# A change to a kernel

A Trainium2 kernel in raw Bass. Each change is traced through the code before it is run; then its result is given, and at the end why.

## The inputs

From the reference program:

~~~python
D_MODEL = 2048
BATCH = 1
SEQ = 256
DEPTH = 1
HEAD_DIM = 128
ATTN_Q_HEADS = 8
ATTN_KV_HEADS = 2
ATTN_GROUP = ATTN_Q_HEADS // ATTN_KV_HEADS
WINDOW = 128
ATTN_BLOCK = 128
ROPE_THETA = 10000.0
RET_HEADS = 8
RET_QK_DIM = 128
RET_V_DIM = 256
RET_CHUNK = 128
PEER_HEADS = 8
PEER_N_KEYS = 128
PEER_N_EXPERTS = PEER_N_KEYS * PEER_N_KEYS
PEER_TOPK = 16
PEER_KEY_DIM = 256
PEER_HALF_DIM = PEER_KEY_DIM // 2
PEER_TOKEN_BLOCK = 128
NORM_EPS = 1e-6
ATTN_Q_W = ATTN_Q_HEADS * HEAD_DIM
ATTN_KV_W = ATTN_KV_HEADS * HEAD_DIM
RET_QK_W = RET_HEADS * RET_QK_DIM
RET_V_W = RET_HEADS * RET_V_DIM
IN_WIDTHS = (ATTN_Q_W, ATTN_KV_W, ATTN_KV_W, RET_QK_W, RET_QK_W, RET_V_W, RET_V_W, D_MODEL, D_MODEL)
IN_WIDTH = ATTN_Q_W + 2 * ATTN_KV_W + 2 * RET_QK_W + 2 * RET_V_W + 2 * D_MODEL
D_MIX = D_MODEL
ATT_HEADS = (D_MIX // 2) // HEAD_DIM
D_ATT = ATT_HEADS * HEAD_DIM
D_RNN = D_MIX - D_ATT
RNN_BLOCKS = 8
RNN_BLOCK = D_RNN // RNN_BLOCKS
CONV_WIDTH = 4
LRU_C = 8.0
def setup_inputs(seed=0):
    out = dict(first_inputs(seed))
    for name, value in second_inputs(seed + 1).items():
        if name != "x":
            out[name + "_2"] = value
    return out
def setup_inputs(seed=0):
    import zlib
    import numpy as np
    out = dict(_drawn_inputs(seed))
    spreads = {}
    factors = {'attn_sinks': 3.276,
     'mix_norm_2': 3.021,
     'b_forget_2': 3.424,
     'q_norm_2': 8.0,
     'k_norm_2': 4.865,
     'b_rec_gate_2': 21.521,
     'b_in_gate_2': 8.0,
     'ple_norm_2': 64.0,
     'ffn_norm_2': 6.499}
    for name, (base, spread) in spreads.items():
        noise = np.random.default_rng([zlib.crc32(name.encode()), seed]).standard_normal(out[name].shape)
        drawn = base * np.exp(spread * noise) if base else spread * noise
        out[name] = __import__('jax').numpy.asarray(drawn.astype(out[name].dtype))
    for name, factor in factors.items():
        out[name] = (out[name] * factor).astype(out[name].dtype)
    return out
~~~

## The kernel

This version passes the check below. Parts that the changes do not touch are left out, as marked.

~~~python
import concourse.bass as bass
from concourse import mybir
from contextlib import ExitStack
P = 128
D = 2048
T2 = 2
KC = D // P
CH = 512
SLOTS = 4
UNIT = 4096
HEADS = 8
HD = 128
EXPERTS = 32
# ... lines 14 to 20 stand in the diff
EPS = 1e-6
NEG = -1e30
LOWEST = -3e38
# ... lines 24 to 54 left out
def places_of_units():
    places, landed, earlier, signals = [], [], [], [0] * SLOTS
# ... lines 57 to 68 left out
def rows_of_up():
    rows, seen = [], {}
    for n in range(PICKS):
# ... lines 72 to 74 left out
        earlier, count = seen.get(b, (None, 0))
        rows.append((b, earlier, count + 1))
        seen[b] = (n, count + 1)
# ... lines 78 to 89 left out
BY_PE = [n for n in range(PICKS) if n % 4 != 3]
PE_COUNT = [sum(m < n for m in BY_PE) for n in range(PICKS + 1)]
# ... lines 92 to 98 stand in the diff
    CONST_AT[_name] = (CONST_W, CONST_W + _width)
    CONST_W += _width
# ... lines 101 to 103 left out
    after = {3: [("rope", 0)], 4: [("x1",)], 5: [("rope", 1)], 6: [("tr", QA, QA, 1024)], 7: [("tr", KA, KA, 256)],
             9: [("S", 0), ("S", 1)], 11: [("T", 0), ("T", 1)], 12: [("V", 0), ("V", 1)], 13: [("rope", 2)],
             14: [("rope", 3)], 16: [("tr", QR, QR, 1024)], 18: [("tr", KR, KR, 1024)], 20: [("gains",)]}
# ... lines 107 to 109 left out
def steps_beside_picks():
    pe, act, dve = {}, {}, {}
    def put(table, tick, *step):
        table.setdefault(tick, []).append(step)
# ... lines 114 to 125 left out
    at = x + 4
    last = []
# ... lines 128 to 180 left out
    at = y + 4
# ... lines 182 to 187 left out
        at = max(at + len(units) * 0.55, x + 2)
# ... lines 189 to 216 left out
    for t in range(T2):
# ... lines 218 to 288 left out
        else:
            a = max(y, r - 1, x[9] - 2)
            for g in range(2):
# ... lines 292 to 295 left out
                put(dve, a + g, "P", n)
                put(pe, a + g + 1, "T", n)
# ... lines 298 to 303 stand in the diff
            put(act, y + 2 * hop, "squares3", t, c)
            if t == 1:
# ... lines 306 to 311 left out
        if t == 0:
# ... lines 313 to 315 left out
            put(pe, y + 5, "route", 0, range(KC))
# ... lines 317 to 321 left out
def two_blocks(nc, A, consts, out):
    f32, u32 = mybir.dt.float32, mybir.dt.uint32
    ALU, ACT, AX = mybir.AluOpType, mybir.ActivationFunctionType, mybir.AxisListType.X
    AFTER1 = steps_of_first_block()
    BESIDE_PE, BESIDE_ACT, BESIDE_DVE, FIFTH, TICKS = steps_beside_picks()
    ds = bass.ds
    ctx = ExitStack()
    with ctx:
        def sb(name, shape, dt=f32):
            return ctx.enter_context(nc.sbuf_tensor(name, shape, dt))
        def sem(name):
            return ctx.enter_context(nc.semaphore(name))
        H = sb("H", [P, T2, D])
        XT = sb("XT", [P, T2, D])
        XS = sb("XS", [P, T2, D])
        W = sb("W", [P, SLOTS, UNIT])
        big = sb("big", [P, 19456])
# ... lines 339 to 346 left out
        GP = sb("GP", [P, KC])
        idx_all = big[:, 18432:18688].bitcast(u32).rearrange("p (t n) -> p t n", t=2)
        gate_all = big[:, 18688:18944].rearrange("p (t n) -> p t n", t=2)
        def const(name):
            return C[:, CONST_AT[name][0]:CONST_AT[name][1]]
        ident = const("ident")
        eps, iota = const("eps"), const("iota64")
# ... lines 354 to 368 left out
        S = [big[:, at:at + 2048].rearrange("p (b n) -> p b n", b=16) for at in (2048, 9728)]
# ... lines 370 to 398 left out
        PT1 = big[:, 17408:18432].rearrange("p (t c) -> p t c", t=2)
        SM1 = big[:, 16384:17408].rearrange("p (n h k) -> p n h k", n=2, h=4)
# ... lines 401 to 409 stand in the diff
        SIL = big[:, 6464:6720]
        HS = big[:, 6720:7744].rearrange("p (b n) -> p b n", b=2)
        HIDT = HS[:, :, 0:256].rearrange("p b (f s) -> p b f s", f=2)
# ... lines 413 to 420 stand in the diff
        COMB = CW[:, :, 0:EXPERTS]
        now_rank = big[:, 10504:10512].rearrange("p (t e) -> p t e", t=2)
# ... lines 423 to 435 stand in the diff
        mx, nmx, rs, es, rden = (small[:, 8 + 4 * j:12 + 4 * j] for j in range(5))
        STATS = small[:, 32:128].rearrange("p (g s) -> p g s", g=16)
# ... lines 438 to 453 left out
        RL = big[:, 14880:14960].rearrange("p (t e) -> p t e", t=2)
        final_rstd = small[:, 28:30]
        ML = small[:, 112:176].rearrange("p (t e) -> p t e", t=2)
        TOPV = small[:, 176:208].rearrange("p (t g e) -> p t g e", t=2, g=2)
        TOPU = small[:, 208:240].bitcast(u32).rearrange("p (t g e) -> p t g e", t=2, g=2)
        TOPF = small[:, 240:272].rearrange("p (t g e) -> p t g e", t=2, g=2)
        GEXP = small[:, 272:280].rearrange("p (t g) -> p t g", t=2)
        RSC = small[:, 280:296].rearrange("p (t g) -> p t g", t=2)
        HOT32 = small[:, 448:512].rearrange("p (t e) -> p t e", t=2)
        bank = [ctx.enter_context(nc.psum_tensor(f"bank{i}", [P, CH], f32)) for i in range(8)]
# ... lines 464 to 470 left out
        rms_ready, xs_ready, x_turned = sem("rms_ready"), sem("xs_ready"), sem("x_turned")
# ... lines 472 to 478 left out
        probs_turned, probs_kept, attended, attn_kept = (
            sem(n) for n in ("probs_turned", "probs_kept", "attended", "attn_kept"))
# ... lines 481 to 500 left out
        peer_done, fin_rms, x2_ready = sem("peer_done"), sem("fin_rms"), sem("x2_ready")
# ... lines 502 to 505 left out
        out2_added, turned3, kept3, logits_ready = (
            sem(n) for n in ("out2_added", "turned3", "kept3", "logits_ready"))
# ... lines 508 to 512 left out
        hsq_ready, hrms_ready, qk_ready = sem("hsq_ready"), sem("hrms_ready"), sem("qk_ready")
        routed, route_in, route_exp, comb_ready = (
# ... lines 515 to 522 stand in the diff
        gu_loaded = [sem(f"gu_loaded{s}") for s in range(SLOTS)]
# ... lines 524 to 543 left out
        def half_slot(half, e):
# ... lines 545 to 552 stand in the diff
            b = n % DOWN_ROWS
            return W[:, 2 + b // 2, (b % 2) * D:(b % 2 + 1) * D]
        def up_row(n):
            b = UP_ROWS[n][0]
            return (W[:, 3, D:2 * D], XS[:, 0, :], XS[:, 1, :], XT[:, 0, :], XT[:, 1, :])[b]
# ... lines 558 to 598 left out
        def _(sp):
# ... lines 600 to 606 left out
            def source(key):
# ... lines 608 to 620 left out
                if w is not None:
                    n, ks = columns(key), depth(key)
# ... lines 623 to 643 left out
            sp.dma_start(C[:, 0:P], consts[:, 0:P]).then_inc(ident_loaded, 16)
            sp.dma_start(gains_raw[0:16, 0, :], A["attn_norm"].rearrange("o (k p) -> (o k) p", p=P)).then_inc(first_gain_loaded, 16)
            x = A["x"][0].rearrange("(t p) n -> p t n", p=P)
            for half in range(2):
                sp.dma_start(H[:, 0, half * 1024:(half + 1) * 1024], x[:, 0, half * 1024:(half + 1) * 1024]).then_inc(x_loaded[half], 16)
            load(0)
            load(1)
            sp.dma_start(C[:, P:], consts[:, P:CONST_W]).then_inc(c_loaded, 16)
            for i in range(2, 4):
                load(i)
            sp.dma_start(H[:, 1, :], x[:, 1, :]).then_inc(x_loaded[2], 16)
# ... lines 655 to 661 left out
            sp.dma_start(HN[0], A["ffn_norm"].to_broadcast([P, D])).then_inc(grow_loaded, 16)
# ... lines 663 to 665 left out
            sp.dma_start(HN[1], A["ffn_norm"].to_broadcast([P, D])).then_inc(grow_loaded, 16)
# ... lines 667 to 672 left out
            sp.dma_start(GROW, A["final_norm"].unsqueeze(0).to_broadcast([P, D])).then_inc(grow_loaded, 16)
            for i in range(INDEX["in2", 0, 0, 4], INDEX["in2", 1, 1, 0]):
                load(i)
# ... lines 676 to 684 stand in the diff
            def load_half(half, e, expert):
                to = half_of(half, e)
                loaded = gu_loaded[half_slot(half, e)]
                run = slice(half * D, (half + 1) * D)
                sp.dma_start(to[:, 0:1, :], wg[:, expert, run]).then_inc(loaded, 16)
                sp.dma_start(to[:, 1:2, :], wu[:, expert, run]).then_inc(loaded, 16)
            def load_down(e, chunks):
                sp.dma_start(WD[:, e, :, :], wd[:, chunks, :]).then_inc(dn_loaded[e], 16)
            for half in range(2):
                for e in range(2):
                    sp.wait_ge(w_used, UG - 3 + 2 * half + e)
                    load_half(half, e, slice(e, e + 1))
            sp.dma_start(PIN, A["p_2"][0, 0].rearrange("(t p) n -> p t n", p=P)).then_inc(ple_loaded, 16)
            sp.wait_ge(rounds_ready, 1)
            n_rounds = sp.value_load(rounds[0:1, 0:1], min_val=1, max_val=MAX_ROUNDS)
            sp.sem_inc(gu_used, 4)
            sp.sem_inc(dn_used, 1)
# ... lines 702 to 727 left out
            for n in range(4):
                sp.wait_ge(out_ready, n + 1)
                sp.dma_start(out_t[:, :, CH * n:CH * (n + 1)], H[:, :, CH * n:CH * (n + 1)]).then_inc(out_stored, 16)
            sp.wait_ge(out_stored, 64)
        @block.gpsimd
        def _(pool):
# ... lines 734 to 744 left out
            pool.dma_start(rowc[:, 0:8], A["attn_sinks"].to_broadcast([P, 8])).then_inc(rows_loaded, 16)
            pool.dma_start(rowc[:, 8:16], A["b_forget_2"].to_broadcast([P, 8])).then_inc(rows_loaded, 16)
            pool.dma_start(rowc[:, 16:144], A["q_norm_2"].to_broadcast([P, P])).then_inc(rows_loaded, 16)
            pool.dma_start(rowc[:, 144:272], A["k_norm_2"].to_broadcast([P, P])).then_inc(rows_loaded, 16)
# ... lines 749 to 751 left out
            pool.dma_start(GP[:, :], A["ffn_norm_2"].rearrange("o (p k) -> p (o k)", p=P)).then_inc(late_rows, 16)
# ... lines 753 to 757 left out
            for n in range(PICKS):
# ... lines 759 to 763 left out
                pool.sem_inc(gathers, 1)
# ... lines 765 to 770 left out
                elif b >= 3:
# ... lines 772 to 777 stand in the diff
                pool.wait_ge(begin_ready, r + 1)
                pool.sem_inc(windows, 1)
                with pool.Fori(0, PAIRS // 2) as i:
# ... lines 781 to 796 stand in the diff
            turns = 0
            def xt(k, t):
                return XT[:, t, k * P:(k + 1) * P]
            def turn_raw():
                for k in range(KC):
                    if k >= 4:
                        pe.wait_ge(xt_dve if k % 2 else xt_act, 4 + (k - 4) // 2 + 1)
                    for t in range(T2):
                        last = pe.transpose(bank[4 + k % 4][:, t * P:(t + 1) * P], H[:, t, k * P:(k + 1) * P], ident)
                    last.then_inc(x_turned, 1)
            def turn_x(t, c):
                turn_four(bank[4 + c], H[:, t, c * CH:(c + 1) * CH]).then_inc(x_turned, 1)
# ... lines 809 to 819 left out
            def unit(key, out, lhs, first, last):
                i = INDEX[key]
                pe.wait_ge(w_loaded[SLOT[i]], LANDED[i])
                ks = depth(key)
# ... lines 824 to 958 left out
            def in1_unit(g, j):
                at, width = IN1[g]
                ks = depth(("in1", 1, g, j))
# ... lines 962 to 1020 left out
            def scores(n):
                nonlocal scored_so_far
                buf, cq, ck, _, _, _ = att(n)
# ... lines 1024 to 1064 left out
            def values(n):
                buf, _, _, cv, _, pt = att(n)
# ... lines 1067 to 1266 left out
            def forget_sums(t):
                pe.wait_ge(sp_done, t + 1)
                pe.wait_ge(gates_ready, 16 * t + 16)
                tri = const("tri")
# ... lines 1271 to 1274 left out
                pe.matmul(bank[3][0:8, 0:P], LF[:, t, :], tri[:, 0:P], start=t == 0, stop=True).then_inc(cum_done, 1)
# ... lines 1276 to 1289 left out
            def turn3(t, c):
                pe.wait_ge(out2_added, 4 * t + c + 1)
                if t == 0:
                    pe.wait_ge(attn_kept, 6)
                    pe.wait_ge(out2_added, 4)
                elif c < 2:
                    pe.wait_ge(scores_ready, 8)
# ... lines 1297 to 1302 stand in the diff
                    if n == P:
                        pe.wait_ge(s_kept, nth(1, 3) + 1)
# ... lines 1305 to 1313 left out
                for kind, *what in BESIDE_PE.get(n, ()):
# ... lines 1315 to 1362 left out
                    elif kind == "route":
                        t, ks = what
                        pe.wait_ge(kept3, 4 * t + ks[-1] // 4 + 1)
# ... lines 1366 to 1393 stand in the diff
                pe.wait_ge(y_dve if n % 2 else y_act, y)
                for t in range(T2):
                    pe.wait_ge(scat_added, added_at + t)
                    pe.matmul(bank[t][:, :], SELT[:, buf, t * P:(t + 1) * P], YS[:, n * CH:(n + 1) * CH],
                              start=True, stop=True).then_inc(scat_mm, 1)
            with pe.Fori(0, n_rounds) as r:
                with pe.Fori(0, PAIRS // 2) as i:
                    for p in range(2):
                        y, added_at = r * (2 * PAIRS) + i * 4 + (2 * p + 1), r * (8 * PAIRS) + i * 16 + (8 * p + 7)
                        pe.wait_ge(window_ready, r * PAIRS + i * 2 + (p + 1))
                        pe.wait_ge(hid_ready, r * PAIRS + i * 2 + (p + 1))
                        for half in range(2):
                            for e in range(2):
                                pe.wait_ge(gu_loaded[half_slot(half, e)], r * (32 * PAIRS) + i * 64 + 32 * (p + 1))
                            for k in range(8):
                                for e in range(2):
                                    lo, hi = e * CAP, (e + 1) * CAP
# ... lines 1411 to 1466 left out
        def _(act):
# ... lines 1468 to 1556 left out
            def keep_scaled(t):
                act.wait_ge(inverted, norm_count(3, t))
                if t == 0:
                    act.wait_ge(late_rows, 4 * 16)
                    act.wait_ge(peer_done, 1)
                act.activation(XS[:, t, :].rearrange("p (k d) -> p k d", k=KC), H[:, t, :].rearrange("p (d k) -> p k d", k=KC),
                               ACT.Copy, scale=rstd[:, t:t + 1]).then_inc(xs_ready, 1)
            def keep_attended(n):
                buf, cq, _, _, _, _ = att(n)
# ... lines 1566 to 1674 left out
            def keep_in2(t, c):
# ... lines 1676 to 1683 left out
                act.activation(P2[:, t, at:at + CH], bank[c % 2][:, :], ACT.Gelu_apprx_tanh if name == "rg" else ACT.Copy,
                               scale=rstd[:, t:t + 1]).then_inc(in2_kept, 1)
            _, choice_exps = steps_of_choice()
            for n in range(TICKS):
                if n < PICKS:
# ... lines 1689 to 1697 left out
                    weigh_it = act.activation(wts[:, j:j + 1], acts[:, j:j + 1], ACT.Copy,
                                              scale=gate_all[:, n // P, n % P:n % P + 1])
# ... lines 1700 to 1708 left out
                for kind, *what in BESIDE_ACT.get(n, ()):
# ... lines 1710 to 1741 left out
                    elif kind == "soft":
                        act.wait_ge(sp_in, what[0] + 1)
                        act.activation(SPZ, SPA, ACT.Exp, scale=-1.0).then_inc(sp_exp, 1)
                    elif kind == "turn_rx":
                        t, j = what
                        act.wait_ge(rx_turned, 2 * t + j + 1)
                        act.activation(RX[:, 4 * j:4 * j + 4, 4:RXP], bank[3 - j][:, :].rearrange("p (b s) -> p b s", b=4),
                                       ACT.Copy).then_inc(rx_kept, 1)
# ... lines 1750 to 1755 left out
                    elif kind == "sums":
                        t = what[0]
                        act.wait_ge(cum_done, t + 1)
                        act.activation(CT[0:8, t * P:(t + 1) * P], bank[3][0:8, 0:P], ACT.Copy).then_inc(cum_kept, 1)
                    elif kind == "lru1":
# ... lines 1761 to 1767 left out
                        for b in range(8):
                            act.activation(RGATE[:, b, :], RGATE[:, b, :], ACT.Tanh,
                                           scale=lru_pos[:, b:b + 1]).then_inc(decay_ready, 1)
# ... lines 1771 to 1774 left out
                    elif kind == "qk":
                        t, w = what
                        act.wait_ge(hsq_ready, 2 * t + w + 1)
                        act.activation(hrms[:, t, :], hrms[:, t, :], ACT.Sqrt, scale=1.0 / HD, bias=eps).then_inc(hrms_ready, 1)
                    elif kind == "turn_qk":
                        t, w = what
                        for j in range(2):
                            at = w * 1024 + j * CH
                            act.wait_ge(qk_turned, 4 * t + 2 * w + j + 1)
                            act.activation(P2[:, t, at:at + CH], bank[2 + j][:, :], ACT.Copy).then_inc(qk_kept, 1)
# ... lines 1785 to 1790 left out
                    elif kind == "squares3":
                        t, c = what
                        square_parts(out2_added, 4 * t + c + 1, t, c, XC.rearrange("p b s -> p (b s)")[:, 0:CH], squares)
# ... lines 1794 to 1796 left out
                    elif kind == "root3":
# ... lines 1798 to 1810 stand in the diff
                with act.Fori(0, PAIRS // 2) as i:
                    for p in range(2):
# ... lines 1813 to 1815 left out
                        act.activation(HS[:, p, :], bank[3][:, :], ACT.Copy).then_inc(selt_kept, 1)
                        for n in (0, 2):
                            act.wait_ge(y_mm, r * (3 * PAIRS) + i * 6 + (3 * p + n + 1))
                            act.activation(YS[:, n * CH:(n + 1) * CH], bank[4 + n][:, :], ACT.Copy).then_inc(y_act, 1)
            keep_norm(4)
            act.wait_ge(turned, 2 * TURNS + 1)
            act.activation(PINT[:, :, 0:256], bank[4][:, :].rearrange("p (t s) -> p t s", t=2), ACT.Copy).then_inc(turn_kept, 1)
            root_mean_square(moe_done, 1, rms_ready)
            act.wait_ge(rstd_ready, 3)
            for n in range(4):
# ... lines 1826 to 1828 left out
                for t in range(T2):
                    act.activation(XSf[:, (2 * (n % 2) + t) * CH:(2 * (n % 2) + t + 1) * CH],
                                   bank[2 * (n % 2) + t][:, :], ACT.Sigmoid, scale=rstd[:, t:t + 1]).then_inc(set_free, 1)
        @block.vector
        def _(dve):
            TT, TS, STT = dve.tensor_tensor, dve.tensor_scalar, dve.scalar_tensor_tensor
# ... lines 1835 to 1842 left out
            def invert(norm, t):
                dve.wait_ge(root_ready, norm_count(norm, t))
                dve.reciprocal(rstd[:, t:t + 1], rms[:, t:t + 1]).then_inc(inverted, 1)
            def keep_x(t, c):
                dve.wait_ge(x_turned, 4 * t + c + 1)
                scale_four(XT[:, t, c * CH:(c + 1) * CH], bank[4 + c], 0, c).then_inc(xt_dve, 1)
            def first_rstd(t):
                dve.wait_ge(rms_ready, t + 1)
                dve.reciprocal(rstd[:, t:t + 1], rms[:, t:t + 1]).then_inc(rstd_ready, 1)
# ... lines 1852 to 2042 left out
            def choose(g):
                t, h0, heads = GROUPS[g]
                blocks = [(h, q) for h in range(heads) for q in range(2)]
                some = slice(0, heads)
# ... lines 2047 to 2091 left out
                places = iota[:, 0:16].unsqueeze(1).unsqueeze(1).to_broadcast([P, heads, 16, 16])
# ... lines 2093 to 2177 left out
            def convolve(t):
# ... lines 2179 to 2195 left out
                dve.sem_inc(conv_ready, 1)
            def lru1(t):
# ... lines 2198 to 2202 left out
                STT(TMP[t], TMP[t], 1.0, RGATE, ALU.add, ALU.mult).then_inc(gap_ready, 1)
# ... lines 2204 to 2218 left out
            def qk1(t, w):
# ... lines 2220 to 2224 left out
                dve.tensor_reduce(hrms[:, t, :], sq.rearrange("p (h d) -> p h d", d=HD), AX, ALU.add).then_inc(hsq_ready, 1)
            def qk2(t, w):
# ... lines 2227 to 2229 left out
                if w == 0:
                    TS(hrstd[:, t, :], hrstd[:, t, :], HD ** -0.5, None, ALU.mult)
                    dve.drain()
                x = P2[:, t, w * 1024:(w + 1) * 1024].rearrange("p (h d) -> p h d", d=HD)
# ... lines 2234 to 2239 stand in the diff
            choices, _ = steps_of_choice()
            for n in range(TICKS):
                if n < PICKS:
# ... lines 2243 to 2249 left out
                    dve.tensor_tensor_reduce(out=down_row(n), in0=down_row(n), in1=HN[n // P], scale=1.0, scalar=0.0,
# ... lines 2251 to 2256 left out
                for kind, *what in BESIDE_DVE.get(n, ()):
# ... lines 2258 to 2277 left out
                    elif kind == "sum":
                        keep_sum(*what)
                        if what[0] == 1:
                            dve.wait_ge(added_rows, 8)
                            dve.sem_inc(peer_done, 1)
                    elif kind == "final":
                        final_norm(*what)
                    elif kind == "rstd2":
# ... lines 2286 to 2289 left out
                        TT(rstd[:, t:t + 1], rstd[:, t:t + 1], final_rstd[:, t:t + 1], ALU.mult).then_inc(inverted, 1)
                    elif kind == "turn2":
                        t, c = what
                        dve.wait_ge(turned2, 4 * t + c + 1)
                        scale_four(XT[:, t, c * CH:(c + 1) * CH], bank[c], 2, c).then_inc(kept2, 1)
# ... lines 2295 to 2322 left out
                    elif kind == "out2":
                        t, c = what
                        dve.wait_ge(w_used, INDEX[("out2", 1, c, 0) if t else ("out2", 0, c // 2, 3)] + 1)
                        h = H[:, t, c * CH:(c + 1) * CH]
                        TT(h, out2_out(t, c)[:, :], h, ALU.add).then_inc(out2_added, 1)
                    elif kind == "turn3":
                        t, c = what
                        dve.wait_ge(turned3, 4 * t + c + 1)
                        scale_four(XT[:, t, c * CH:(c + 1) * CH], turn3_out(t, c), 3, c).then_inc(kept3, 1)
                    elif kind == "sum3":
                        sum_parts(1, what[0], sums_ready)
                    elif kind == "rstd3":
                        invert(3, what[0])
# ... lines 2336 to 2418 stand in the diff
            dve.drain()
            dve.reciprocal(RSC[:, :, 1:3], RSC[:, :, 1:3])
            dve.drain()
            TT(RSC[:, :, 2:3], RSC[:, :, 2:3], RSC[:, :, 1:2], ALU.mult)
            dve.drain()
            TT(RSC[:, :, 3:4], RSC[:, :, 2:3], RSC[:, :, 0:1], ALU.mult)
            dve.drain()
            for t in range(T2):
                TS(COMB[:, t, :], iota[:, 0:EXPERTS], TOPF[:, t, 1, 0:1], RSC[:, t, 2:3], ALU.is_equal, ALU.mult)
# ... lines 2428 to 2441 stand in the diff
            def add_rows(at):
                for n in range(4):
                    for t in range(T2):
                        dve.wait_ge(scat_mm, at + (2 * n + t + 1))
                        h = H[:, t, n * CH:(n + 1) * CH]
                        TT(h, bank[t][:, :], h, ALU.add).then_inc(scat_added, 1)
            with dve.Fori(0, n_rounds) as r:
                select(0, RANK, CW, 0)
                with dve.Fori(0, PAIRS // 2) as i:
                    dve.tensor_copy(now_rank, RANK[:, :, ds(i * 4 + 2, 4)])
                    dve.tensor_copy(now_cw, CW[:, :, ds(i * 4 + 2, 4)])
                    dve.drain()
                    for p in range(2):
# ... lines 2455 to 2458 left out
                        for n in (1, 3):
                            if n == 1:
                                dve.wait_ge(y_mm, r * (3 * PAIRS) + i * 6 + (3 * p + 2))
                            else:
# ... lines 2463 to 2470 stand in the diff
                dve.sem_inc(begin_ready, 1)
            add_rows(n_rounds * (8 * PAIRS))
            dve.drain()
            dve.sem_inc(moe_done, 1)
            scale_turned(4)
            dve.wait_ge(rms_ready, 3)
            dve.reciprocal(rstd, rms).then_inc(rstd_ready, 1)
            for n in range(4):
# ... lines 2479 to 2481 left out
                for t in range(T2):
                    TT(x[:, t, :], x[:, t, :], bank[4 + 2 * (n % 2) + t][:, :], ALU.mult)
                dve.drain()
                h = H[:, :, n * CH:(n + 1) * CH]
# ... lines 2486 to 2490 left out
    def put(name, value):
        a, b = CONST_AT[name]
        c[:, a:b] = value
# ... lines 2494 to 2521 left out
def kernel(**inputs):
# ... lines 2523 to 2532 left out
    consts = nc.dram_tensor("consts", (P, CONST_W + PACKED), mybir.dt.float32, kind="ExternalInput").ap()
# ... lines 2534 to 2537 left out
~~~

## The check

Each version is built for the chip and then run in the instruction-level simulator with its race detector on. The run must end, and the outputs must be finite and agree with the reference within bounds. A version can fail by a data race, a semaphore race, a deadlock, NaN or inf, wrong values, a read of memory that it has not written, or a refusal by the build. The simulator fills memory that was never written with NaN and refuses most reads of bytes that still belong to an earlier tile.

## Change 1, to the kernel above

~~~diff
--- before.py
+++ after.py
@@ -14,7 +14,8 @@
 DE = 256
 CAP = 64
 PAIRS = EXPERTS // 2
-MAX_ROUNDS = 2 * P // CAP
+CAPT = CAP // T2
+MAX_ROUNDS = P // CAPT
 TOPK = 16
 BATCH = 2 * TOPK
 PICKS = T2 * P
@@ -92,7 +93,7 @@
 DVE_COUNT = [sum(m < n for m in BY_DVE) for n in range(PICKS + 1)]
 CONST_AT = {}
 CONST_W = 0
-PACKED = 512
+PACKED = 2 * P
 for _name, _width in (("ident", 128), ("cos", 128), ("sin", 128), ("wmask", 256), ("cmask", 256),
                       ("decay", 1024), ("qdecay", 8), ("kdecay", 8), ("tri", 256), ("sel", 1024),
                       ("iota64", 64), ("eps", 1)):
@@ -298,6 +299,9 @@
                 put(act, a + g + 1, "T", n)
                 put(pe, a + g + 2, "V", n)
                 put(act, a + g + 2, "V", n)
+            put(dve, a + 4, "experts", 0)
+            put(pe, a + 6, "rank", 0)
+            put(dve, a + 7, "places", 0)
         for c in range(4):
             y = when["out2", 1, c, 0] if t else when["out2", 0, c // 2, 3]
             put(dve, y + hop, "out2", t, c)
@@ -401,9 +405,9 @@
         SMQ = big[:, 4096:5120].rearrange("p (h k) -> p h k", h=4)
         PTQ = big[:, 5120:6144].rearrange("p (t c) -> p t c", t=2)
         XTE = XS[:, :, :].rearrange("p b (k s) -> p b k s", k=KC)
-        PACK_W = PACKED + CAP
-        XPA = XT[:, :, :].rearrange("p t n -> p (t n)")[:, 0:7 * PACK_W].rearrange("p (k s) -> p k s", k=7)
-        XPB = big[:, 0:9 * PACK_W].rearrange("p (k s) -> p k s", k=9)
+        PACK_W = PACKED + CAPT
+        XPA = XT[:, :, 0:7 * PACK_W].rearrange("p t (k s) -> p t k s", k=7)
+        XPB = big[:, 0:T2 * 9 * PACK_W].rearrange("p (t k s) -> p t k s", t=T2, k=9)
         PIN = big[:, 5184:5696].rearrange("p (t n) -> p t n", t=2)
         PINT = big[:, 5696:6208].rearrange("p (t n) -> p t n", t=2)
         HID = big[:, 6208:6464]
@@ -413,8 +417,9 @@
         SELT = HS[:, :, 256:512]
         SELW = big[:, 7744:8256].rearrange("p (b t s) -> p b t s", b=2, t=2)
         YS = big[:, 8256:10304]
-        SELP = big[:, 8256:9280].rearrange("p (t s) -> p t s", t=2)
-        iota512 = big[:, 18944:19456]
+        SELP = big[:, 8256:8256 + T2 * PACKED].rearrange("p (t s) -> p t s", t=2)
+        SELQ = big[:, 8256 + T2 * PACKED:8256 + (T2 + 1) * PACKED]
+        places_iota = big[:, 18944:18944 + PACKED]
         PICK = big[:, 10304:10368].rearrange("p (t e) -> p t e", t=2)
         RANK = big[:, 10368:10436].rearrange("p (t e) -> p t e", t=2)
         CW = big[:, 10436:10504].rearrange("p (t e) -> p t e", t=2)
@@ -423,13 +428,13 @@
         now_cw = big[:, 10512:10520].rearrange("p (t e) -> p t e", t=2)
         most, over = big[:, 10520:10521], big[:, 10521:10524]
         rounds = big[:, 10524:10525].bitcast(mybir.dt.int32)
-        BEGIN = big[:, 10528:10560]
-        begin = big[:, 10560:10592].bitcast(mybir.dt.int32)
-        COUNT = big[:, 10592:10624]
-        ONE = big[:, 10624:10752].rearrange("p (q t e) -> p q t e", q=2, t=2)
-        AT = big[:, 10752:10816].rearrange("p (t e) -> p t e", t=2)
-        ONE_AT = big[:, 10816:10944].rearrange("p (q t e) -> p q t e", q=2, t=2)
-        PLACE = big[:, 10944:10948].rearrange("p (q t) -> p q t", q=2)
+        BEGIN = big[:, 10528:10592]
+        begin = big[:, 10592:10656].bitcast(mybir.dt.int32)
+        COUNT = big[:, 10656:10720]
+        ONE = big[:, 10720:10848].rearrange("p (t q e) -> p t q e", q=2, t=2)
+        AT = big[:, 10848:10912].rearrange("p (t e) -> p t e", t=2)
+        ONE_AT = big[:, 10912:11040].rearrange("p (t q e) -> p t q e", q=2, t=2)
+        PLACE = big[:, 11040:11044].rearrange("p (t q) -> p t q", q=2)
         WD = big[:, 11264:19456].rearrange("p (e f n) -> p e f n", e=2, f=2)
         WUP = big[:, 11264:15360].rearrange("p (k n) -> p k n", k=2)
         ss, rms, rstd = small[:, 0:2], small[:, 2:4], small[:, 4:6]
@@ -515,8 +520,8 @@
             sem(n) for n in ("routed", "route_in", "route_exp", "comb_ready"))
         ranked, rounds_ready, sel_ready, iota_loaded = (
             sem(n) for n in ("ranked", "rounds_ready", "sel_ready", "iota_loaded"))
-        places_ready, packed_mm, packed_act, packed_dve, begin_ready, windows, window_ready = (
-            sem(n) for n in ("places_ready", "packed_mm", "packed_act", "packed_dve", "begin_ready", "windows",
+        places_ready, packed_mm, packed_first, packed_act, packed_dve, begin_ready, windows, window_ready = (
+            sem(n) for n in ("places_ready", "packed_mm", "packed_first", "packed_act", "packed_dve", "begin_ready", "windows",
                              "window_ready"))
         silu_ready, hid_ready, selt_mm, selt_kept, y_mm, y_act, y_dve = (
             sem(n) for n in ("silu_ready", "hid_ready", "selt_mm", "selt_kept", "y_mm", "y_act", "y_dve"))
@@ -545,8 +550,12 @@
             return 2 * half + e
         def half_of(half, e):
             return W[:, half_slot(half, e), :].rearrange("p (g n) -> p g n", g=2)
-        def packed(k):
-            return XPA[:, k, 0:PACKED] if k < 7 else XPB[:, k - 7, 0:PACKED]
+        def packed(t, k):
+            return XPA[:, t, k, 0:PACKED] if k < 7 else XPB[:, t, k - 7, 0:PACKED]
+        def pack_out(t, k):
+            return bank[4 * t + k // 2 % 3][:, k % 2 * PACKED:(k % 2 + 1) * PACKED]
+        def packed_pair(k):
+            return XPA[:, 1, k:k + 2, 0:PACKED] if k < 7 else XPB[:, 1, k - 7:k - 5, 0:PACKED]
         def moving(half, e, k):
             return half_of(half, e)[:, :, k * DE:(k + 1) * DE]
         def down_row(n):
@@ -676,9 +685,9 @@
             sp.wait_ge(dotted, PICKS)
             sp.wait_ge(added, len(BY_PE))
             sp.wait_ge(added_dve, len(BY_DVE))
+            sp.dma_start(places_iota, consts[:, CONST_W:CONST_W + PACKED]).then_inc(iota_loaded, 16)
             for i in range(INDEX["in2", 1, 1, 0], UG):
                 load(i)
-            sp.dma_start(iota512, consts[:, CONST_W:CONST_W + PACKED]).then_inc(iota_loaded, 16)
             wg = A["w_expert_gate_2"].rearrange("o e (p k) n -> p (o e) (k n)", p=P)
             wu = A["w_expert_up_2"].rearrange("o e (p k) n -> p (o e) (k n)", p=P)
             wd = A["w_expert_down_2"].rearrange("o e (k p) n -> p (o e k) n", p=P)
@@ -772,6 +781,11 @@
                     pool.wait_ge(w_used, INDEX[("query", 1, 15) if b == 4 else ("query", 0, 3, 3)] + 1)
                 pool.sem_inc(gathers, 1)
                 pool.indirect_dma_start(up_row(n), None, up_t, row).then_inc(up_in[b], 16)
+            pool.wait_ge(peer_done, 1)
+            for c in range(4):
+                pool.wait_ge(out2_added, 4 + c + 1)
+                pool.tensor_copy(XS[:, 1, :].rearrange("p (k d) -> p k d", k=KC)[:, :, 32 * c:32 * c + 32],
+                                 H[:, 1, c * CH:(c + 1) * CH].rearrange("p (d k) -> p k d", k=KC)).then_inc(xs_ready, 1)
             pool.wait_ge(rounds_ready, 1)
             n_rounds = pool.value_load(rounds[0:1, 0:1], min_val=1, max_val=MAX_ROUNDS)
             with pool.Fori(0, n_rounds) as r:
@@ -781,16 +795,21 @@
                     for p in range(2):
                         pool.wait_ge(gu_used, r * (2 * PAIRS) + i * 4 + (2 * p + 2))
                         pool.sem_inc(windows, 1)
-                        at = [pool.value_load(begin[0:1, ds(i * 4 + (2 * p + e), 1)], min_val=0, max_val=PACKED)
-                              for e in range(2)]
+                        at = [[pool.value_load(begin[0:1, ds(i * 4 + (EXPERTS * t + 2 * p + e), 1)], min_val=0, max_val=PACKED)
+                               for t in range(T2)] for e in range(2)]
+                        pool.wait_ge(packed_first, KC // 2)
+                        pool.wait_ge(packed_act, 2)
+                        pool.wait_ge(packed_dve, 2)
+                        for e in range(2):
+                            for t in range(T2):
+                                to = e * CAP + t * CAPT
+                                pool.tensor_copy(XTE[:, p, 0:7, to:to + CAPT], XPA[:, t, :, ds(at[e][t], CAPT)])
                         pool.wait_ge(packed_act, 4)
-                        pool.wait_ge(packed_dve, 3)
+                        pool.wait_ge(packed_dve, 4)
                         for e in range(2):
-                            pool.tensor_copy(XTE[:, p, 0:7, e * CAP:(e + 1) * CAP], XPA[:, :, ds(at[e], CAP)])
-                        pool.wait_ge(packed_act, 8)
-                        pool.wait_ge(packed_dve, 8)
-                        for e in range(2):
-                            last = pool.tensor_copy(XTE[:, p, 7:16, e * CAP:(e + 1) * CAP], XPB[:, :, ds(at[e], CAP)])
+                            for t in range(T2):
+                                to = e * CAP + t * CAPT
+                                last = pool.tensor_copy(XTE[:, p, 7:16, to:to + CAPT], XPB[:, t, :, ds(at[e][t], CAPT)])
                         last.then_inc(window_ready, 1)
         @block.tensor
         def _(pe):
@@ -1297,6 +1316,31 @@
                 else:
                     pe.wait_ge(kept3, 4 * t + c - 1)
                 turn_four(turn3_out(t, c), H[:, t, c * CH:(c + 1) * CH]).then_inc(turned3, 1)
+            def rank(t):
+                pe.wait_ge(comb_ready, t + 1)
+                if t == 0:
+                    pe.wait_ge(probs_kept, 8)
+                tri = const("tri")
+                for j in range(2):
+                    mm = pe.matmul(bank[7][:, (2 * t + j) * EXPERTS:(2 * t + j + 1) * EXPERTS], tri[:, j * P:(j + 1) * P],
+                                   PICK[:, t, :], start=True, stop=True)
+                mm.then_inc(ranked, 1)
+            def pack(t, pairs):
+                for j in pairs:
+                    if j == 0:
+                        pe.wait_ge(places_ready, t + 1)
+                        pe.wait_ge(xs_ready, 5 if t else 1)
+                        pe.wait_ge(out2_added, 7)
+                        if t == 1:
+                            pe.wait_ge(kept3, 8)
+                            pe.wait_ge(logits_ready, 2)
+                    if j >= 3 and t == 0:
+                        pe.wait_ge(packed_first, j - 2)
+                    elif j >= 3:
+                        pe.wait_ge(packed_dve if j % 2 else packed_act, (j - 3) // 2 + 1)
+                    for k in (2 * j, 2 * j + 1):
+                        mm = pe.matmul(pack_out(t, k), XS[:, t, k * P:(k + 1) * P], SELP[:, t, :], start=True, stop=True)
+                    mm.then_inc(packed_mm, 1)
             pe.wait_ge(late_rows, 4 * 16)
             for n in range(TICKS):
                 if n < PICKS:
@@ -1366,28 +1410,15 @@
                         if t == 1 and ks[0] == 0:
                             pe.wait_ge(probs_kept, 8)
                         route(t, ks)
-            pe.wait_ge(comb_ready, 1)
-            tri = const("tri")
-            for o, a in ((0, 0), (EXPERTS, P)):
-                mm = pe.matmul(bank[5][:, o:o + EXPERTS], tri[:, a:a + P], PICK[:, 0, :], start=True, stop=o == 0)
-            pe.matmul(bank[5][:, EXPERTS:2 * EXPERTS], tri[:, 0:P], PICK[:, 1, :], start=False, stop=True)
-            for t in range(T2):
-                mm = pe.matmul(bank[5][:, 2 * EXPERTS:3 * EXPERTS], tri[:, P:2 * P], PICK[:, t, :],
-                               start=t == 0, stop=t == 1)
-            mm.then_inc(ranked, 1)
-            pe.wait_ge(out2_added, 8)
-            pe.wait_ge(logits_ready, 2)
-            pe.wait_ge(places_ready, 1)
-            pe.wait_ge(xs_ready, 2)
-            for k in range(KC):
-                if k >= 4:
-                    pe.wait_ge(packed_dve if k % 2 else packed_act, (k - 4) // 2 + 1)
-                for t in range(T2):
-                    mm = pe.matmul(bank[4 + k % 4][:, :], XS[:, t, k * P:(k + 1) * P], SELP[:, t, :],
-                                   start=t == 0, stop=t == 1)
-                mm.then_inc(packed_mm, 1)
-            pe.wait_ge(packed_act, 8)
-            pe.wait_ge(packed_dve, 8)
+                    elif kind == "rank":
+                        rank(*what)
+            pack(0, range(0, 5))
+            rank(1)
+            pack(0, range(5, KC // 2))
+            pack(1, range(KC // 2))
+            pe.wait_ge(packed_act, 4)
+            pe.wait_ge(packed_dve, 4)
+            pe.wait_ge(packed_first, KC // 2)
             pe.wait_ge(rounds_ready, 1)
             n_rounds = pe.value_load(rounds[0:1, 0:1], min_val=1, max_val=MAX_ROUNDS)
             def scatter(n, buf, y, added_at):
@@ -1798,13 +1829,18 @@
                         root(sums_ready, what[0] + 3, what[0], root_ready)
                     elif kind == "scale3":
                         keep_scaled(*what)
-            keep_scaled(1)
-            act.wait_ge(route_in, 1)
+            def keep_packed(t, j, kept):
+                act.wait_ge(packed_mm, KC // 2 * t + j + 1)
+                for k in (2 * j, 2 * j + 1):
+                    last = act.activation(packed(t, k), pack_out(t, k), ACT.Copy, scale=GP[:, k:k + 1])
+                last.then_inc(kept, 1)
+            for j in range(KC // 2):
+                keep_packed(0, j, packed_first)
+            act.wait_ge(route_in, 2)
             act.activation(GEXP, GEXP, ACT.Exp)
             act.activation(RSC[:, :, 0:1], RSC[:, :, 0:1], ACT.Exp).then_inc(route_exp, 1)
-            for k in range(0, KC, 2):
-                act.wait_ge(packed_mm, k + 1)
-                act.activation(packed(k), bank[4 + k % 4][:, :], ACT.Copy, scale=GP[:, k:k + 1]).then_inc(packed_act, 1)
+            for j in range(1, KC // 2, 2):
+                keep_packed(1, j, packed_act)
             act.wait_ge(rounds_ready, 1)
             n_rounds = act.value_load(rounds[0:1, 0:1], min_val=1, max_val=MAX_ROUNDS)
             with act.Fori(0, n_rounds) as r:
@@ -2234,6 +2270,72 @@
                 TT(x, x, hrstd[:, t, :].unsqueeze(2).to_broadcast([P, 8, HD]), ALU.mult)
                 dve.drain()
                 TT(x, x, qk_gain[w].unsqueeze(1).to_broadcast([P, 8, HD]), ALU.mult).then_inc(qk_ready, 1)
+            def choose_experts(t):
+                dve.drain()
+                for g in range(2):
+                    seen = RL[:, t, 0:8] if g == 0 else ML[:, t, :]
+                    dve.max(TOPV[:, t, g, :], seen)
+                    dve.drain()
+                    dve.max_index(TOPU[:, t, g, :], TOPV[:, t, g, :], seen)
+                    dve.drain()
+                    dve.tensor_copy(TOPF[:, t, g, :], TOPU[:, t, g, :])
+                    dve.drain()
+                    if g == 0:
+                        pick, drop = RSC[:, t, 4:8], HOT32[:, t, 0:4]
+                        TS(pick, iota[:, 0:4], TOPF[:, t, 0, 0:1], None, ALU.is_equal)
+                        dve.drain()
+                        TS(drop, pick, -1.0, -LOWEST, ALU.add, ALU.mult)
+                        m = ML[:, t, :].rearrange("p (g e) -> p g e", g=4)
+                        TT(m, RL[:, t, 8:40].rearrange("p (g e) -> p g e", g=4), pick.unsqueeze(2).to_broadcast([P, 4, 8]), ALU.mult)
+                        dve.drain()
+                        TT(m, m, drop.unsqueeze(2).to_broadcast([P, 4, 8]), ALU.add)
+                        dve.drain()
+                for q in range(2):
+                    TS(ONE[:, t, q, :], iota[:, 0:EXPERTS], TOPF[:, t, 1, q:q + 1], None, ALU.is_equal)
+                dve.drain()
+                TT(PICK[:, t, :], ONE[:, t, 0, :], ONE[:, t, 1, :], ALU.add).then_inc(comb_ready, 1)
+                TS(GEXP[:, t, :], RL[:, t, 0:4], TOPV[:, t, 0, 0:1], None, ALU.subtract)
+                TT(RSC[:, t, 0:1], TOPV[:, t, 1, 1:2], TOPV[:, t, 1, 0:1], ALU.subtract)
+                dve.drain()
+                dve.sem_inc(route_in, 1)
+                dve.memset(RANK[:, t, EXPERTS:EXPERTS + 2], -1.0)
+                dve.memset(CW[:, t, EXPERTS:EXPERTS + 2], 0.0)
+                if t == 0:
+                    dve.memset(SELW, 0.0)
+                    for tt in range(T2):
+                        dve.memset(XPB[:, tt, :, PACKED:], 0.0)
+                    dve.memset(XPA[:, 0, :, PACKED:], 0.0)
+                else:
+                    dve.memset(XPA[:, 1, :, PACKED:], 0.0)
+            def count_experts(t):
+                some = slice(EXPERTS * t, EXPERTS * (t + 1))
+                dve.wait_ge(ranked, t + 1)
+                ranks = bank[7][:, 2 * t * EXPERTS:(2 * t + 1) * EXPERTS]
+                dve.tensor_copy(COUNT[:, some], bank[7][:, (2 * t + 1) * EXPERTS:(2 * t + 2) * EXPERTS])
+                dve.drain()
+                dve.tensor_tensor_scan(BEGIN[:, some], const("tri")[:, P:P + EXPERTS], COUNT[:, some], 0.0, ALU.mult, ALU.add)
+                TT(RANK[:, t, 0:EXPERTS], ranks, PICK[:, t, :], ALU.mult)
+                dve.drain()
+                TT(BEGIN[:, some], BEGIN[:, some], COUNT[:, some], ALU.subtract)
+                TS(RANK[:, t, 0:EXPERTS], RANK[:, t, 0:EXPERTS], -1.0, None, ALU.add)
+                dve.drain()
+                STT(AT[:, t, :], ranks, -1.0, BEGIN[:, some], ALU.add, ALU.add)
+                dve.tensor_copy(begin[:, some], BEGIN[:, some])
+                dve.drain()
+                TT(ONE_AT[:, t, :, :], ONE[:, t, :, :], AT[:, t, :].unsqueeze(1).to_broadcast([P, 2, EXPERTS]), ALU.mult)
+                dve.drain()
+                dve.tensor_reduce(PLACE[:, t, :], ONE_AT[:, t, :, :], AX, ALU.add)
+            def place_choices(t):
+                one = [SELP[:, t, :], SELQ]
+                dve.wait_ge(iota_loaded, 16)
+                dve.drain()
+                for q in range(2):
+                    if t == 0:
+                        TS(one[q], places_iota, PLACE[:, t, q:q + 1], None, ALU.is_equal)
+                    else:
+                        TS(one[q], places_iota, PLACE[:, t, q:q + 1], rstd[:, t:t + 1], ALU.is_equal, ALU.mult)
+                dve.drain()
+                TT(one[0], one[0], one[1], ALU.add).then_inc(places_ready, 1)
             for _ in choose(0):
                 pass
             coming, steps = iter(()), 1
@@ -2336,83 +2438,33 @@
                     elif kind == "logits":
                         dve.memset(RL[:, :, 4:8], LOWEST)
                         logits(*what)
+                    elif kind == "experts":
+                        dve.wait_ge(attended, 8)
+                        choose_experts(*what)
+                    elif kind == "places":
+                        count_experts(*what)
+                        place_choices(*what)
             dve.sem_inc(hid_ready, 1)
             dve.sem_inc(scat_added, 8)
             dve.sem_inc(y_act, 2)
             dve.sem_inc(y_dve, 2)
             logits(1)
-            dve.drain()
-            for g in range(2):
-                seen = RL[:, :, 0:8] if g == 0 else ML
-                for t in range(T2):
-                    dve.max(TOPV[:, t, g, :], seen[:, t, :])
-                dve.drain()
-                for t in range(T2):
-                    dve.max_index(TOPU[:, t, g, :], TOPV[:, t, g, :], seen[:, t, :])
-                dve.drain()
-                dve.tensor_copy(TOPF[:, :, g, :], TOPU[:, :, g, :])
-                dve.drain()
-                if g == 0:
-                    pick, drop = RSC[:, :, 4:8], HOT32[:, :, 0:4]
-                    for t in range(T2):
-                        TS(pick[:, t, :], iota[:, 0:4], TOPF[:, t, 0, 0:1], None, ALU.is_equal)
-                    dve.drain()
-                    TS(drop, pick, -1.0, -LOWEST, ALU.add, ALU.mult)
-                    m = ML.rearrange("p t (g e) -> p t g e", g=4)
-                    TT(m, RL[:, :, 8:40].rearrange("p t (g e) -> p t g e", g=4), pick.unsqueeze(3).to_broadcast([P, 2, 4, 8]), ALU.mult)
-                    dve.drain()
-                    TT(m, m, drop.unsqueeze(3).to_broadcast([P, 2, 4, 8]), ALU.add)
-                    dve.drain()
-            for q in range(2):
-                for t in range(T2):
-                    TS(ONE[:, q, t, :], iota[:, 0:EXPERTS], TOPF[:, t, 1, q:q + 1], None, ALU.is_equal)
-            dve.drain()
-            TT(PICK, ONE[:, 0, :, :], ONE[:, 1, :, :], ALU.add).then_inc(comb_ready, 1)
-            for t in range(T2):
-                TS(GEXP[:, t, :], RL[:, t, 0:4], TOPV[:, t, 0, 0:1], None, ALU.subtract)
-            TT(RSC[:, :, 0:1], TOPV[:, :, 1, 1:2], TOPV[:, :, 1, 0:1], ALU.subtract)
-            dve.drain()
-            dve.sem_inc(route_in, 1)
-            dve.memset(RANK[:, :, EXPERTS:EXPERTS + 2], -1.0)
-            dve.memset(CW[:, :, EXPERTS:EXPERTS + 2], 0.0)
-            dve.memset(SELT[:, 1, :], 0.0)
-            dve.memset(YS[:, 1536:2048], 0.0)
-            dve.memset(XPA[:, :, PACKED:], 0.0)
-            dve.wait_ge(ranked, 1)
-            ranks = bank[5][:, 0:2 * EXPERTS].rearrange("p (t e) -> p t e", t=2)
-            dve.tensor_copy(COUNT, bank[5][:, 2 * EXPERTS:3 * EXPERTS])
-            dve.drain()
-            dve.tensor_tensor_scan(BEGIN, const("tri")[:, P:P + EXPERTS], COUNT, 0.0, ALU.mult, ALU.add)
-            TT(RANK[:, :, 0:EXPERTS], ranks, PICK, ALU.mult)
-            dve.drain()
-            TT(BEGIN, BEGIN, COUNT, ALU.subtract)
-            TS(RANK[:, :, 0:EXPERTS], RANK[:, :, 0:EXPERTS], -1.0, None, ALU.add)
-            dve.drain()
-            STT(AT, ranks, -1.0, BEGIN.unsqueeze(1).to_broadcast([P, 2, EXPERTS]), ALU.add, ALU.add)
-            dve.tensor_copy(begin, BEGIN)
-            dve.drain()
-            TT(ONE_AT, ONE, AT.unsqueeze(1).to_broadcast([P, 2, 2, EXPERTS]), ALU.mult)
-            dve.drain()
-            dve.tensor_reduce(PLACE, ONE_AT, AX, ALU.add).then_inc(begin_ready, 1)
-            dve.wait_ge(iota_loaded, 16)
-            dve.drain()
-            for t in range(T2):
-                TS(SELP[:, t, :], iota512, PLACE[:, 0, t:t + 1], None, ALU.is_equal)
-            dve.drain()
-            for t in range(T2):
-                last = STT(SELP[:, t, :], iota512, PLACE[:, 1, t:t + 1], SELP[:, t, :], ALU.is_equal, ALU.add)
-            last.then_inc(places_ready, 1)
-            dve.memset(XPB[:, :, PACKED:], 0.0)
+            choose_experts(1)
+            count_experts(1)
+            place_choices(1)
+            dve.sem_inc(begin_ready, 1)
             dve.tensor_reduce(most, COUNT, AX, ALU.max)
             dve.drain()
             for m in range(1, MAX_ROUNDS):
-                TS(over[:, m - 1:m], most, float(m * CAP), None, ALU.is_gt)
+                TS(over[:, m - 1:m], most, float(m * CAPT), None, ALU.is_gt)
             dve.drain()
             dve.tensor_reduce(most, over, AX, ALU.add)
             dve.drain()
             TS(rounds, most, 1.0, None, ALU.add)
             dve.drain()
             dve.sem_inc(rounds_ready, 1)
+            dve.memset(SELT[:, 1, :], 0.0)
+            dve.memset(YS[:, 1536:2048], 0.0)
             dve.wait_ge(route_exp, 1)
             dve.tensor_reduce(RSC[:, :, 1], GEXP, AX, ALU.add)
             TS(RSC[:, :, 2:3], RSC[:, :, 0:1], 1.0, None, ALU.add)
@@ -2428,14 +2480,16 @@
                 TS(HOT32[:, t, :], iota[:, 0:EXPERTS], TOPF[:, t, 1, 1:2], RSC[:, t, 3:4], ALU.is_equal, ALU.mult)
             dve.drain()
             TT(COMB, COMB, HOT32, ALU.add)
-            for k in range(1, KC, 2):
-                dve.wait_ge(packed_mm, k + 1)
-                TS(packed(k), bank[4 + k % 4][:, :], GP[:, k:k + 1], None, ALU.mult).then_inc(packed_dve, 1)
+            for j in range(0, KC // 2, 2):
+                dve.wait_ge(packed_mm, KC // 2 + j + 1)
+                TT(packed_pair(2 * j), bank[4 + j % 3][:, :].rearrange("p (k s) -> p k s", k=2),
+                   GP[:, 2 * j:2 * j + 2].unsqueeze(2).to_broadcast([P, 2, PACKED]), ALU.mult).then_inc(packed_dve, 1)
             n_rounds = dve.value_load(rounds[0:1, 0:1], min_val=1, max_val=MAX_ROUNDS)
             def select(buf, rank, weight, e0):
                 for e in range(2):
                     for t in range(T2):
-                        TS(SELW[:, buf, t, e * CAP:(e + 1) * CAP], iota, rank[:, t, e0 + e:e0 + e + 1],
+                        at = e * CAP + t * CAPT
+                        TS(SELW[:, buf, t, at:at + CAPT], iota[:, 0:CAPT], rank[:, t, e0 + e:e0 + e + 1],
                            weight[:, t, e0 + e:e0 + e + 1], ALU.is_equal, ALU.mult)
                 dve.drain()
                 dve.sem_inc(sel_ready, 1)
@@ -2463,8 +2517,8 @@
                                 dve.wait_ge(dn_used, r * PAIRS + i * 2 + (p + 2))
                             dve.tensor_copy(YS[:, n * CH:(n + 1) * CH], bank[4 + n][:, :]).then_inc(y_dve, 1)
                 dve.wait_ge(window_ready, r * PAIRS + PAIRS)
-                TS(RANK[:, :, :], RANK[:, :, :], -float(CAP), None, ALU.add)
-                TS(BEGIN, BEGIN, float(CAP), float(PACKED), ALU.add, ALU.min)
+                TS(RANK[:, :, :], RANK[:, :, :], -float(CAPT), None, ALU.add)
+                TS(BEGIN, BEGIN, float(CAPT), float(PACKED), ALU.add, ALU.min)
                 dve.drain()
                 dve.tensor_copy(begin, BEGIN)
                 dve.drain()
~~~

### Trace

1. Hunks in order.
 - Constants: CAPT = 64 // 2 = 32, MAX_ROUNDS = 128 // 32 = 4, PACKED = 256.
 - Schedule: `experts`, `rank` and `places` for t = 0 at ticks a+4, a+6, a+7.
 - Views: XPA, XPB, SELP and places_iota change, SELQ is new, and BEGIN through PLACE move or grow.
 - New semaphore packed_first; new pack_out and packed_pair.
 - SP: the iota load goes ahead of the last unit loads.
 - Pool: copies H[:, 1] into XS[:, 1] with four increments of xs_ready; windows are copied per tile.
 - PE: rank uses bank 7; pack uses banks 0-2 and 4-6.
 - ACT: all t = 0 pairs and the odd t = 1 pairs. DVE: routing is split per t and takes the even t = 1 pairs; select works per tile.

2. Extents. PACK_W = 256 + 32 = 288. XPA takes 7 * 288 = 2016 of 2048 columns per tile. XPB takes 2 * 9 * 288 = 5184 columns, and PIN starts at 5184. SELP is 8256:8768 and SELQ 8768:9024. BEGIN, begin and COUNT hold 64 columns each; PLACE ends at 11044, below WD at 11264. `over` has three columns, and range(1, 4) fills three. begin is at most 256 after the min, so a 32-wide window ends at 288. The views fit.

3. Meaning of the split. At most 128 tokens of one tile can choose an expert, so four rounds of 32 cover a tile. Each token picks two experts, so a tile packs 256 places. `tri[:, 0:P]` gives ranks and `tri[:, P:2P]` the totals, now per tile; the scan runs over each tile's 32 totals. `most` reduces over all 64 totals. Window columns are e*64 + t*32, and select writes those same columns. The other blocks of SELW must be zero, and `dve.memset(SELW, 0.0)` supplies that for both buffers.

4. Is the RMS scale lost for t = 1? Pool copies H unscaled, where ACT used to apply rstd. place_choices(1) uses `rstd[:, t:t + 1], ALU.is_equal, ALU.mult`, so the one-hot carries rstd of each token. The matmul contracts over tokens, so the product is the same. Both q terms carry it and never name the same place. The column map also matches: chunk c holds d = 32c to 32c+31 of "(d k)", written to 32c:32c+32 of "(k d)".

5. PSUM in pack. t = 0 uses banks 0, 1, 2; j = 3 waits `packed_first` 1, which is j = 0, and j = 7 waits 5, which is j = 4. For t = 1, j = 3 waits packed_dve 1 (j = 0), j = 4 waits packed_act 1 (j = 1), j = 5 packed_dve 2 (j = 2), j = 7 packed_dve 3 (j = 4). Each is the previous user of that bank. Two halves share a bank with start=True in both: the Trainium skill's PSUM page says first_mm clears the bits and not the data, and neither half accumulates, so the first half survives. The pair increments only after its second half, so no reader meets the PE inside the bank.

6. Bank 7. rank(0) writes columns 0:64 and rank(1) 128:192. Could rank(1) collide with DVE reading rank(0)? rank(1) waits comb_ready 2, raised in choose_experts(1), after count_experts(0) and its drains. Matmul operands are fp32 in SBUF. For the first write, `probs_kept` 8 is waited; other users of bank 7 stand in unprinted lines.

7. Liveness at the tail. PE pack(0, 0..4) needs ACT's packed_first only. rank(1) needs DVE's choose_experts(1), which waits on neither ACT nor PE inside. pack(0, 5..7) follows; then pack(1) needs places_ready 2, after ranked 2. ACT drains all of t = 0, waits route_in 2, runs the exps, then takes pairs 1, 3, 5, 7. DVE waits route_exp, then takes pairs 0, 2, 4, 6. pack(1) j = 0, 1, 2 need no drain. There is no cycle: route_in 2 precedes ranked 2 on DVE.

8. Pool loop. k = 0..6 needs t = 1 pairs 0 to 3: DVE has 0 and 2, so packed_dve 2; ACT has 1 and 3, so packed_act 2. The rest needs 4 and 4. XTE[:, 0] overwrites XS[:, 0]; packed_first 8 means pack(0) has read it. XTE[:, 1] is written at p = 1, after the 4 and 4 waits of p = 0, so pack(1) has read XS[:, 1].

9. packed_pair: j = 0 and 2 give XPA k = 0:2 and 4:6; j = 4 gives XPB 1:3, j = 6 gives 5:7. The straddling pair 6, 7 is j = 3, on ACT one k at a time. DVE's TT has one PSUM input and one broadcast SBUF input, which is legal. Pool touches only SBUF.

10. The SELT and YS memsets move after the rounds_ready increment. Does the PE's first scatter read them unordered, since y_dve and hid_ready are primed early? PE waits packed_dve 4 before its loop, and those increments follow the memsets on DVE with drains between. That closes it. begin_ready likewise comes after the drains of place_choices(1), behind the copy to begin.

11. Early memsets in choose_experts(0). The tails of XPB cross SMQ (4096:5120) and PTQ (5120:6144); `dve.wait_ge(attended, 8)` puts the last value matmuls before them. XPA[:, 0] overlies XT[:, 0], read by route(0); logits(0) has to have that result first. Its tick, and other live aliases below column 5184, are not printed.

12. iota earlier. 18944:19200 follows gate_all and lies in WD; the load now follows the dotted and added waits. It must land before `places`, and it is issued ahead of the t = 1 units from `INDEX["in2", 1, 1, 0]` on, so SP cannot be stuck behind DVE.

13. xs_ready has two writers: ACT's keep_scaled(0) once and Pool four times. Can PE's wait for 1 be met by Pool? Pool's first increment follows out2_added 5, hence an out2 unit of t = 1, which consumes the attention output that ACT kept around a+3. If scale3 of t = 0 sits earlier in ACT's order, its increment comes first. The t = 0 logits have to precede a+4, which suggests that place, though the scale3 tick is unprinted. The wait for 5 needs all increments and is unambiguous. XS[:, 1] as an up row is freed by peer_done, which Pool waits.

14. Weighing. No printed line yields a certain fault. The riskiest items are the xs_ready wait for 1 shared by ACT and Pool, and the early tail memsets. The second is closed on its printed aliases by `dve.wait_ge(attended, 8)`; the first depends on ACT's tick order. Space, banks, counts and arithmetic agree. The forecast is a pass, with a semaphore race on xs_ready as the leading alternative.

Verdict before the run: it passes the check (chance of passing: 61 in 100).

### Result

The version passed the check. It also gave the right result on a Trainium2 chip.

## Why change 1 passed

A near version failed with a data race:

~~~text
PsumBankConflict: PSUM bank conflict (core 0): Activation READ(bank0) and the earlier PE WRITE(bank0) both use PSUM bank 0, partitions 0-31, and nothing orders them: the earlier instruction is PE instruction #3097 and engine Activation is only synchronized with PE instructions through #3094.
Prior Instruction I-8004 :  PE Matmult out=[dt.float32@bank0_set+256:[[512, 128], [1, 256]]] in=[dt.float32@big_set+8256:[[19456, 128], [1, 256]], dt.float32@XS_set+384:[[4096, 128], [1, 128]]] start_tensor_calc=True stop_tensor_calc=True tile_size=(128, 128) tile_position=(0, 0)  update:S[packed_mm]++1
[cut]
~~~

From that version to this one (the hunks that bear on the fault; 3 others are left out):

~~~diff
--- before.py
+++ after.py
@@ -554,5 +554,7 @@
             return XPA[:, t, k, 0:PACKED] if k < 7 else XPB[:, t, k - 7, 0:PACKED]
         def pack_out(t, k):
-            return bank[3 * t + t + k % 3][:, k // 3 % 2 * PACKED:(k // 3 % 2 + 1) * PACKED]
+            return bank[4 * t + k // 2 % 3][:, k % 2 * PACKED:(k % 2 + 1) * PACKED]
+        def packed_pair(k):
+            return XPA[:, 1, k:k + 2, 0:PACKED] if k < 7 else XPB[:, 1, k - 7:k - 5, 0:PACKED]
         def moving(half, e, k):
             return half_of(half, e)[:, :, k * DE:(k + 1) * DE]
@@ -1333,9 +1335,11 @@
                             pe.wait_ge(kept3, 8)
                             pe.wait_ge(logits_ready, 2)
-                    if k >= 6 and t == 0:
-                        pe.wait_ge(packed_first, k - 5)
-                    elif k >= 6:
-                        pe.wait_ge(packed_dve if k % 2 else packed_act, (k - 6) // 2 + 1)
-                    pe.matmul(pack_out(t, k), XS[:, t, k * P:(k + 1) * P], SELP[:, t, :], start=True, stop=True).then_inc(packed_mm, 1)
+                    if j >= 3 and t == 0:
+                        pe.wait_ge(packed_first, j - 2)
+                    elif j >= 3:
+                        pe.wait_ge(packed_dve if j % 2 else packed_act, (j - 3) // 2 + 1)
+                    for k in (2 * j, 2 * j + 1):
+                        mm = pe.matmul(pack_out(t, k), XS[:, t, k * P:(k + 1) * P], SELP[:, t, :], start=True, stop=True)
+                    mm.then_inc(packed_mm, 1)
             pe.wait_ge(late_rows, 4 * 16)
             for n in range(TICKS):
@@ -1826,13 +1830,16 @@
                     elif kind == "scale3":
                         keep_scaled(*what)
-            for k in range(KC):
-                act.wait_ge(packed_mm, k + 1)
-                act.activation(packed(0, k), pack_out(0, k), ACT.Copy, scale=GP[:, k:k + 1]).then_inc(packed_first, 1)
+            def keep_packed(t, j, kept):
+                act.wait_ge(packed_mm, KC // 2 * t + j + 1)
+                for k in (2 * j, 2 * j + 1):
+                    last = act.activation(packed(t, k), pack_out(t, k), ACT.Copy, scale=GP[:, k:k + 1])
+                last.then_inc(kept, 1)
+            for j in range(KC // 2):
+                keep_packed(0, j, packed_first)
             act.wait_ge(route_in, 2)
             act.activation(GEXP, GEXP, ACT.Exp)
             act.activation(RSC[:, :, 0:1], RSC[:, :, 0:1], ACT.Exp).then_inc(route_exp, 1)
-            for k in range(0, KC, 2):
-                act.wait_ge(packed_mm, KC + k + 1)
-                act.activation(packed(1, k), pack_out(1, k), ACT.Copy, scale=GP[:, k:k + 1]).then_inc(packed_act, 1)
+            for j in range(1, KC // 2, 2):
+                keep_packed(1, j, packed_act)
             act.wait_ge(rounds_ready, 1)
             n_rounds = act.value_load(rounds[0:1, 0:1], min_val=1, max_val=MAX_ROUNDS)
@@ -2474,7 +2481,8 @@
             dve.drain()
             TT(COMB, COMB, HOT32, ALU.add)
-            for k in range(1, KC, 2):
-                dve.wait_ge(packed_mm, KC + k + 1)
-                TS(packed(1, k), pack_out(1, k), GP[:, k:k + 1], None, ALU.mult).then_inc(packed_dve, 1)
+            for j in range(0, KC // 2, 2):
+                dve.wait_ge(packed_mm, KC // 2 + j + 1)
+                TT(packed_pair(2 * j), bank[4 + j % 3][:, :].rearrange("p (k s) -> p k s", k=2),
+                   GP[:, 2 * j:2 * j + 2].unsqueeze(2).to_broadcast([P, 2, PACKED]), ALU.mult).then_inc(packed_dve, 1)
             n_rounds = dve.value_load(rounds[0:1, 0:1], min_val=1, max_val=MAX_ROUNDS)
             def select(buf, rank, weight, e0):
~~~

The place most easily broken is the packing through half banks. PACKED is 256, so two outputs share one 512-column bank.

In the near version `pack_out` chose `k % 3` for the bank and `k // 3 % 2` for the half. k = 0 and k = 3 therefore shared bank 0, yet waits began at `if k >= 6`. After `act.wait_ge(packed_mm, k + 1)` for k = 0, ACT could read one half while PE wrote the other.

The message fits: the write is at `bank0_set+256` with `XS_set+384`, which is 3 * 128, so k = 3. ACT was synchronized through #3094, and the writer is #3097, three later. That the read is k = 0 is likely; the message does not name it.

Here `bank[4 * t + k // 2 % 3]` puts both halves of pair j in one bank. `mm.then_inc(packed_mm, 1)` follows the second matmul, and ACT increments only after both reads (DVE reads the pair at once). Reuse waits at `if j >= 3`, for pair j - 3. So no reader overlaps PE in a bank.

The rule is in the message and the Trainium skill's PSUM page: disjoint columns of one bank and quadrant still collide. The t = 1 banks had the same gap (not run). The near version on a chip: not run.

The trace in hindsight. The forecast was right. Step 5 decided it: it recounted the reuse waits and saw that "The pair increments only after its second half". It left out t = 1, j = 6, which waits packed_act 2, for j = 3.

Step 6 is false in "rank(1) 128:192": `(2 * t + j) * EXPERTS` with t = 1 gives columns 64:128. Its ordering by comb_ready 2 stands. Step 7 is too narrow in "needs ACT's packed_first only": at j == 0 pack(0) also waits places_ready 1, xs_ready 1 and out2_added 7.

Step 14 ranked xs_ready and the tail memsets as riskiest and passed over the bank sharing that the near version failed on. Step 13 guessed the scale3 tick, and steps 6 and 11 left other users of bank 7 and further aliases to unprinted lines. The pass shows that the checker found no fault there; the order itself stays unprinted.

To carry over. When a change puts two matmul outputs in halves of one PSUM bank, check that the reader waits for the last write to the whole bank and that the next writer waits for every read of it, since disjoint columns still conflict.
